# A change to a kernel

A Trainium2 kernel in Tile for eight cores. Each change is traced through the code before it is run; then its result is given, and at the end why.

## The inputs

From the reference program:

~~~python
D_MODEL = 1024
BATCH = 1
SEQ = 1024
DEPTH = 1
GRID_W = 64
CTX_LEN = 256
N_MIXERS = 2
M_HEADS = 4
M_DV = D_MODEL // M_HEADS
M_DK = M_DV // 2
M_CHUNK = 128
M_PROJ = 2 * M_HEADS * M_DK + 2 * M_HEADS * M_DV + 4 * M_HEADS
F_GROUPS = 8
F_GROUP_DIM = D_MODEL // F_GROUPS
FFN_DIM = 2816
CONV_W = 3
EPS = 1e-6
kernel_name = "hybrid_mlstm_fourier_dit_block"
_drawn_inputs = setup_float32
def setup_float32(seed: int = 0) -> dict:
    key = jax.random.key(0)
    ks = jax.random.split(key, 24)
    D, F = D_MODEL, FFN_DIM
    NA = (DEPTH + N_MIXERS - 1) // N_MIXERS
    NB = DEPTH // N_MIXERS
    nrm = jax.random.normal
    x = nrm(ks[0], (BATCH, SEQ, D), jnp.float32)
    c = nrm(ks[1], (BATCH, D), jnp.float32)
    ctx = nrm(ks[2], (BATCH, CTX_LEN, D), jnp.float32)
    c_ctx = nrm(ks[3], (D,), jnp.float32)
    ada_w = nrm(ks[4], (DEPTH, D, 6 * D), jnp.float32) * D ** -0.5
    ada_b = 0.02 * nrm(ks[5], (DEPTH, 6 * D), jnp.float32)
    pre_mix_g = 1.0 + 0.05 * nrm(ks[6], (DEPTH, D), jnp.float32)
    post_mix_g = 1.0 + 0.05 * nrm(ks[7], (DEPTH, D), jnp.float32)
    pre_ffn_g = 1.0 + 0.05 * nrm(ks[8], (DEPTH, D), jnp.float32)
    post_ffn_g = 1.0 + 0.05 * nrm(ks[9], (DEPTH, D), jnp.float32)
    ffn_up_w = nrm(ks[10], (DEPTH, D, 2 * F), jnp.float32) * D ** -0.5
    ffn_conv_w = nrm(ks[11], (DEPTH, CONV_W, F), jnp.float32) * CONV_W ** -0.5
    ffn_conv_b = 0.02 * nrm(ks[12], (DEPTH, F), jnp.float32)
    ffn_down_w = nrm(ks[13], (DEPTH, F, D), jnp.float32) * F ** -0.5
    m_in_w = nrm(ks[14], (NA, D, M_PROJ), jnp.float32) * D ** -0.5
    lin_b = 0.02 * nrm(ks[15], (NA, M_PROJ - 4 * M_HEADS), jnp.float32)
    f_base = jnp.linspace(3.0, 6.0, M_HEADS, dtype=jnp.float32)
    gn = 0.1 * nrm(ks[16], (NA, 4, M_HEADS), jnp.float32)
    gate_b = gn + jnp.stack([jnp.zeros_like(f_base), f_base, jnp.zeros_like(f_base), f_base])[None]
    m_in_b = jnp.concatenate([lin_b, gate_b.reshape(NA, 4 * M_HEADS)], axis=-1)
    m_norm_g = 1.0 + 0.05 * nrm(ks[17], (NA, M_HEADS * M_DV), jnp.float32)
    m_out_w = nrm(ks[18], (NA, M_HEADS * M_DV, D), jnp.float32) * (M_HEADS * M_DV) ** -0.5
    f_out_w = nrm(ks[19], (NB, D, D), jnp.float32) * D ** -0.5
    f_out_b = 0.02 * nrm(ks[20], (NB, D), jnp.float32)
    return {"x": x, "c": c, "ctx": ctx, "c_ctx": c_ctx,
            "ada_w": ada_w, "ada_b": ada_b,
            "pre_mix_g": pre_mix_g, "post_mix_g": post_mix_g,
            "pre_ffn_g": pre_ffn_g, "post_ffn_g": post_ffn_g,
            "ffn_up_w": ffn_up_w, "ffn_conv_w": ffn_conv_w, "ffn_conv_b": ffn_conv_b,
            "ffn_down_w": ffn_down_w,
            "m_in_w": m_in_w, "m_in_b": m_in_b, "m_norm_g": m_norm_g, "m_out_w": m_out_w,
            "f_out_w": f_out_w, "f_out_b": f_out_b}
def setup_float32(seed=0):
    import zlib
    import numpy as np
    out = dict(_drawn_inputs(seed))
    spreads = {}
    factors = {'ffn_conv_b': 7.751}
    for name, (base, spread) in spreads.items():
        noise = np.random.default_rng([zlib.crc32(name.encode()), seed]).standard_normal(out[name].shape)
        drawn = base * np.exp(spread * noise) if base else spread * noise
        out[name] = __import__('jax').numpy.asarray(drawn.astype(out[name].dtype))
    for name, factor in factors.items():
        out[name] = (out[name] * factor).astype(out[name].dtype)
    return out
def setup_inputs():
    return {k: jnp.asarray(v).astype(jnp.bfloat16) for k, v in setup_float32(0).items()}
~~~

## The kernel

This version passes the check below. Parts that the changes do not touch are left out, as marked.

~~~python
import concourse.bass as bass
from concourse import libnrt, mybir
AX = ("core_a", "core_b", "hbm")
BF = mybir.dt.bfloat16
F32 = mybir.dt.float32
ACT = mybir.ActivationFunctionType
ALU = mybir.AluOpType
AXX = mybir.AxisListType.X
EPS = 1e-6
NEG = -1e30
def input_shard_spec():
    return {
        "c": (None, AX),
        "c_ctx": (AX,),
        "ada_w": (None, AX, None),
    }
def kernel(tc, ins, outs):
    nc = tc.nc
    out = outs[0]
    V, S, G, T = nc.vector, nc.scalar, nc.gpsimd, nc.tensor
    ds = bass.ds
    pid = nc.partition_id()
    hd = pid // 2
    par = pid % 2
    partner = hd * 2 + par * (-1) + 1
    x, ctx = ins["x"], ins["ctx"]
    w_in, b_in = ins["m_in_w"], ins["m_in_b"]
    with tc.sbuf_pool(name="sb", bufs=1) as sb, tc.sbuf_pool(name="wk", bufs=4) as wk, tc.psum_pool(
        name="ps", bufs=6
    ) as psp, tc.psum_pool(name="pacc", bufs=1) as pacc:
        def ps(shape, dtype=F32):
            return psp.tile(shape, dtype, name="ps", tag="ps")
        def st(shape, dtype, name, tag=None):
            return sb.tile(shape, dtype, name=name, tag=tag or name)
        S.preload_act_table_set("natural_log_exp_and_others")
        sync_dep = mybir.DependencyInfo(mybir.DependencyClass.Sync, mybir.DependencyReason.DATA)
        def after(ins_, first):
            tc.add_manual_dep(ins_.ins, first.ins.name, sync_dep, reason="hold")
            return ins_
        c2 = st([128, 2], BF, "c2")
        G.dma_start(out=c2[:, 0:1], in_=ins["c"][0].unsqueeze(1))
        G.dma_start(out=c2[:, 1:2], in_=ins["c_ctx"][:].unsqueeze(1))
        adaw = st([128, 6144], BF, "adaw")
        nc.sync.dma_start(out=adaw[:, 0:2048], in_=ins["ada_w"][0, :, 0:2048])
        xx = [st([128, 2, 2, 1024], BF, f"xx{n}", tag=f"w{n}") for n in range(3)]
        xt = [xx[i // 2][:, 0, i % 2] for i in range(6)]
        xs = [xx[i // 2][:, 1, i % 2] for i in range(6)]
        for i in range(4):
            nc.sync.dma_start(
                out=xt[2 + i], in_=x[0, ds(128 * i + par * (512 + 128 * (3 - 2 * i)), 128), :]
            )
        for i in range(2):
            nc.sync.dma_start(out=xt[i], in_=ctx[0, ds(128 * i + par * (128 * (1 - 2 * i)), 128), :])
        vr = st([56, 128], BF, "vr")
        vr1 = st([28, 128], BF, "vr1")
        vr2 = st([88, 128], BF, "vr2")
        def rows(ap):
            return ap.rearrange("(a b) -> a b", b=128)
        S.dma_start(out=vr[0:48, :], in_=rows(ins["ada_b"][0]))
        S.dma_start(out=vr[48:56, :], in_=rows(ins["pre_mix_g"][0]))
        idf = st([128, 128], F32, "idf")
        G.memset(idf[:], 1.0)
        G.affine_select(out=idf[:], in_=idf[:], compare_op=ALU.is_equal, fill=0.0, base=0, pattern=[[-1, 128]], channel_multiplier=1)
        idb = st([128, 128], BF, "idb")
        G.tensor_copy(idb[:], idf[:])
        nidb = st([128, 128], BF, "nidb")
# ... lines 67 to 74 left out
        brow = st([1, 516], BF, "brow")
        b16 = st([1, 16], BF, "b16")
        G.dma_start(out=b16[:], in_=b_in[0:1, 3072:3088])
        G.dma_start(out=brow[:, 0:256], in_=b_in[0:1, ds(hd * 256 + 1024, 256)])
        G.dma_start(out=brow[:, 260:516], in_=b_in[0:1, ds(hd * 256 + 2048, 256)])
        G.dma_start(out=vr1[26:27, :], in_=b_in[0:1, ds(hd * 128, 128)])
        G.dma_start(out=vr1[27:28, :], in_=b_in[0:1, ds(hd * 128 + 512, 128)])
        for row, name in [(0, "pre_ffn_g"), (8, "post_mix_g"), (16, "post_ffn_g")]:
            G.dma_start(out=vr1[row : row + 8, :], in_=rows(ins[name][0]))
        G.dma_start(out=vr1[24:26, :], in_=rows(ins["m_norm_g"][0, ds(hd * 256, 256)]))
# ... lines 85 to 90 left out
        G.tensor_copy(tri[:], stk[:, ds(par, 2), :])
        G.tensor_scalar(out=msk[:], in0=tri[:], scalar1=-1.0, scalar2=-NEG, op0=ALU.add, op1=ALU.mult)
        def rsq(o, i, scale):
            G.tensor_scalar(out=o, in0=i, scalar1=scale, scalar2=EPS, op0=ALU.mult, op1=ALU.add)
            G.tensor_tensor(o, o, mhalf[:, 0 : o.shape[1]], op=ALU.pow)
        epsc = st([128, 1], F32, "epsc")
        V.memset(epsc[:], EPS)
        def rsa(o, i, scale):
            S.activation(o, i, ACT.Ln, scale=scale, bias=epsc[:])
            return S.activation(o, o, ACT.Exp, scale=-0.5)
        w3 = w_in[0].rearrange("(k p) n -> p k n", p=128)
        gw16 = st([128, 8, 16], BF, "gw16")
        wkk = st([128, 8, 128], BF, "wkk")
        wq = st([128, 8, 128], BF, "wq")
        wv = st([128, 8, 260], BF, "wv")
        wo = st([128, 8, 256], BF, "wo")
        wout = [st([128, 4, 1024], BF, f"wout{i}", tag=f"w{9 + i}") for i in range(2)]
        xr = st([128, 1024], BF, "xr")
        u3 = ins["ffn_up_w"][0].rearrange("(k p) n -> p k n", p=128)
        d3 = ins["ffn_down_w"][0].rearrange("(f p) n -> p f n", p=128)
# ... lines 111 to 114 left out
        slots = [f"w{i}" for i in (0, 1, 2, 3, 4, 5, 6, 7, 8, 9, 10, 0, 1, 2, 3, 4, 5)]
        fw = {}
        def load(n, gate=None):
            kind, q = pieces[n]
            t = st([128, 4096], BF, f"fw{n}", tag=slots[n])
            if kind == "u":
                v = t[:].rearrange("p (a k n) -> p a k n", a=2, k=8)
                d = [nc.sync.dma_start(out=v[:, a], in_=u3[:, :, a * 2816 + q * 256 : a * 2816 + q * 256 + 256]) for a in range(2)]
            else:
                v = t[:].rearrange("p (f n) -> p f n", n=1024)
                d = [
                    nc.sync.dma_start(out=v[:, 2 * h : 2 * h + 2], in_=d3[:, 4 * q + 2 * h : 4 * q + 2 * h + 2, :])
                    for h in range(2 if q < 5 else 1)
                ]
            if gate is not None:
                for i in d:
                    after(i, gate)
            fw[(kind, q)] = v
        adas = st([128, 96], F32, "adas")
        adr1 = st([128, 8, 32], F32, "adr1")
        adr2 = st([128, 8, 64], F32, "adr2")
        mx = st([128, 2], F32, "mx")
        mall = st([128, 8, 2], F32, "mall")
        stx = st([128, 258], BF, "stx")
        stall = st([128, 8, 258], BF, "stall")
        yT = st([128, 2, 512], BF, "yT")
        yall = st([128, 2, 8, 64], BF, "yall")
        fin = [st([128, 512], BF, f"fin{h}") for h in range(2)]
        fa = [st([128, 8, 512], BF, f"fa{h}") for h in range(2)]
        with tc.collective(
            replica_groups=[list(range(8))],
            shared_outs=[adr1[:], adr2[:], mall[:], stall[:], yall[:], fa[0][:], fa[1][:]],
            sems=7,
        ) as cc:
            sems = list(cc.sems)
            def bcast(o, i, **kw):
                s = sems.pop(0)
                inc = cc.remote_dma_broadcast_einops(o, i, remote_sem=s, **kw)
                cc.wait_inc(s, inc, acquire=[o])
# ... lines 154 to 160 left out
            for ct in range(16):
                T.matmul(pa[:, 2 * ct : 2 * ct + 2], lhsT=adaw[:, ct * 128 : (ct + 1) * 128], rhs=csil[:], start=True, stop=True)
            ad1 = V.tensor_copy(adas[:, 0:32], pa[:, 0:32])
            bcast(adr1[:], adas[:, 0:32], repeat="R p f -> S p R f")
            def held(**kw):
                after(nc.sync.dma_start(**kw), ad1)
            held(out=gw16[:], in_=w3[:, :, 3072:3088])
            held(out=wv[:, :, 0:256], in_=w3[:, :, ds(hd * 256 + 1024, 256)])
            held(out=wq[:], in_=w3[:, :, ds(hd * 128, 128)])
            held(out=wkk[:], in_=w3[:, :, ds(hd * 128 + 512, 128)])
            held(out=wo[:], in_=w3[:, :, ds(hd * 256 + 2048, 256)])
            held(out=adaw[:, 2048:6144], in_=ins["ada_w"][0, :, 2048:6144])
            held(out=vr2[0:66, :], in_=ins["ffn_conv_w"][0].rearrange("j (a b) -> (j a) b", b=128))
            held(out=vr2[66:88, :], in_=rows(ins["ffn_conv_b"][0]))
            wo3 = ins["m_out_w"][0].rearrange("(k p) n -> p k n", p=128)
            for i in range(2):
                held(out=wout[i][:], in_=wo3[:, 4 * i : 4 * i + 4, :])
            held(out=xr[0:64, :], in_=x[0, ds(pid * 64, 64), :])
            held(out=xr[64:128, :], in_=x[0, ds(hd * (-128) + par * 64 + 896, 64), :])
            for n in range(3):
                load(n, ad1)
            pv = ps([128, 84], BF)
            T.transpose(pv[:, 0:56], vr[:], idb[0:56, 0:56])
            vt = st([128, 84], F32, "vt")
            S.copy(vt[:, 0:56], pv[:, 0:56])
            b16v = b16[:].rearrange("p (g h) -> p g h", h=4)
            G.tensor_copy(brow[:, 256:258].unsqueeze(2), b16v[:, ds(par * 2, 2), ds(hd, 1)])
            G.tensor_copy(brow[:, 258:260].unsqueeze(2), b16v[:, ds(par * (-2) + 2, 2), ds(hd, 1)])
            pb = ps([128, 260])
            T.matmul(pb[:], lhsT=onesb[:], rhs=brow[:, 0:260], start=True, stop=True)
            bb = st([128, 260], F32, "bb")
            S.copy(bb[:], pb[:])
            def warm(n, rhs):
                p = ps([128, 512])
                for _ in range(n):
                    T.matmul(p[:, 0 : rhs.shape[1]], lhsT=idb[:], rhs=rhs, start=True, stop=True)
            warm(20, nidb[:])
            ss = st([128, 6], F32, "ss")
# ... lines 199 to 202 left out
            for n, i in enumerate(order):
                if n % 2 == 0:
                    S.activation(junk[:], xt[i], ACT.Square, accum_out=ss[:, i : i + 1])
                else:
# ... lines 207 to 209 left out
                    for q in (lo, lo + 1):
                        if lo == 0:
                            S.activation(xs[q], xt[q], ACT.Copy, scale=rs[:, q : q + 1])
                        else:
                            V.tensor_scalar_mul(xs[q], xt[q], rs[:, q : q + 1])
            ptx = [ps([128, 2, 512], BF) for _ in range(4)]
            for i in range(4):
                for k in range(8):
                    T.transpose(ptx[k // 2][:, k % 2, i * 128 : (i + 1) * 128], xs[2 + i][:, k * 128 : (k + 1) * 128], idb[:])
            ptc = [pacc.tile([128, 4, 256], BF, name="ptc", tag=f"acc{i}") for i in range(2)]
# ... lines 220 to 233 left out
            hxT = st([128, 8, 768], BF, "hxT")
            def affine(o, i, a, b, act):
                if act:
                    return S.activation(o, i, ACT.Identity, scale=a, bias=b)
                else:
                    return V.tensor_scalar(out=o, in0=i, scalar1=a, scalar2=b, op0=ALU.mult, op1=ALU.add)
# ... lines 240 to 249 left out
            vv = st([128, 6, 257], BF, "vv")
            V.memset(vv[:, :, 256:257], 1.0)
            def vmm(p, i, k):
                T.matmul(p[:], lhsT=hxT[:, k, i * 128 : (i + 1) * 128], rhs=wv[:, k, :], start=(k == 0), stop=(k == 7))
            def vevac(p, i):
                V.tensor_tensor(lz[:, :, i], p[:, 256:258], bb[:, 256:258], op=ALU.add)
                if i >= 2:
                    V.tensor_tensor(lz[:, :, 11 - i], p[:, 258:260], bb[:, 258:260], op=ALU.add)
                V.tensor_tensor(vv[:, i, 0:256], p[:, 0:256], bb[:, 0:256], op=ALU.add)
            p0, p1 = ps([128, 260]), ps([128, 260])
            for k in kk:
# ... lines 261 to 269 left out
            V.tensor_copy(vt[:, 56:84], pv1[:])
            V.tensor_scalar_mul(ng[:], vt[:, 80:82], 0.5)
            qT = st([128, 512], BF, "qT")
            kT = st([128, 768], BF, "kT")
            sg = st([128, 4, 256], F32, "sg")
            def oproj(j):
                p = ps([128, 256])
                T.matmul(p[:], lhsT=onesb[:], rhs=brow[:, 260:516], start=True, stop=False)
                for k in range(8):
                    T.matmul(p[:], lhsT=hxT[:, k, 256 + j * 128 : 384 + j * 128], rhs=wo[:, k, :], start=False, stop=(k == 7))
                return S.activation(sg[:, j, :], p[:], ACT.Tanh, scale=0.5)
# ... lines 281 to 284 left out
            with tc.issue_after(ln.ins):
                S.preload_act_table_set("exp_and_others")
            V.scalar_tensor_tensor(lf[:], in0=z, scalar=0.0, in1=lf[:], op0=ALU.min, op1=ALU.subtract)
            ex = st([128, 12], F32, "ex")
            V.memset(ex[:], 0.0)
# ... lines 290 to 309 left out
            oproj(0)
# ... lines 311 to 314 left out
            dm = st([128, 8], F32, "dm")
            def diag(d):
                pd = ps([128, 4, 128])
                for j in range(4):
                    col = 2 + j if d == 0 else 6 + j
                    T.matmul(pd[:, j, :], lhsT=ab[:, col : col + 1].to_broadcast([128, 128]), rhs=idb[:], start=True, stop=False)
                    T.matmul(pd[:, j, :], lhsT=idb[:], rhs=msk[:, 1 - d, :], start=False, stop=True)
                V.tensor_reduce(out=dm[:, 4 * d : 4 * d + 4], in_=pd[:], axis=AXX, op=ALU.max)
            diag(0)
            diag(1)
            pm = ps([128, 10])
            T.matmul(pm[:], lhsT=tm[:].to_broadcast([10, 128]), rhs=idf[0:10, 0:10], start=True, stop=True)
            pk = ps([128, 512])
            for k in range(8):
                T.matmul(pk[:], lhsT=wkk[:, k, :], rhs=hxT[:, k, 256:768], start=(k == 0), stop=(k == 7))
            S.activation(kT[:, 256:768], pk[:], ACT.Identity, bias=vt[:, 83:84])
# ... lines 331 to 334 left out
            oproj(1)
            tms = st([128, 10], F32, "tms")
            V.tensor_copy(tms[:], pm[:])
            rm = st([128, 12], F32, "rm")
            G.memset(rm[:, 0:1], 0.0)
            G.memset(rm[:, 7:8], NEG)
# ... lines 341 to 349 left out
            M = st([128, 8], F32, "M")
# ... lines 351 to 358 left out
            vt2 = st([128, 88], F32, "vt2")
            def ada_cols():
                V.tensor_reduce(out=mod[:, 16:48, :].rearrange("p a b -> p (a b)"), in_=adr2[:].rearrange("p r f -> p f r"), axis=AXX, op=ALU.add)
                V.tensor_tensor(mv[:], mod[:, 16:48, 0], vt[:, 16:48], op=ALU.add)
                V.scalar_tensor_tensor(A2[:], in0=mv[:, 16:24], scalar=1.0, in1=vt[:, 56:64], op0=ALU.add, op1=ALU.mult)
                V.tensor_tensor(pgc[:, 0, :], mv[:, 0:8], vt[:, 64:72], op=ALU.mult)
                V.tensor_tensor(pgc[:, 1, :], mv[:, 24:32], vt[:, 72:80], op=ALU.mult)
            def ada_rows():
                for a in range(2):
                    for hf in range(2):
                        p = ps([128, 4, 128])
                        for k in range(4):
                            kx = hf * 4 + k
                            T.matmul(p[:, k, :], lhsT=pgc[:, a, kx : kx + 1].to_broadcast([128, 128]), rhs=idb[:], start=True, stop=True)
                        S.copy(pgb[:, a, hf * 512 : (hf + 1) * 512], p[:].rearrange("p a b -> p (a b)"))
                p = ps([128, 88], BF)
                T.transpose(p[:], vr2[:], idb[0:88, 0:88])
                S.copy(vt2[:], p[:])
            Pall = st([128, 10, 512], BF, "Pall", tag="adaw")
            Pn = [Pall[:, i] for i in range(6)]
            Pf = [Pall[:, 6 + i] for i in range(4)]
            def brow_mm(p, j, col, d, masked):
                T.matmul(p[:, j * 128 : (j + 1) * 128], lhsT=Mb[:, col : col + 1].to_broadcast([128, 128]), rhs=nidb[:], start=True, stop=not masked)
                if masked:
                    T.matmul(p[:, j * 128 : (j + 1) * 128], lhsT=idb[:], rhs=msk[:, d, :], start=False, stop=True)
            def score(i):
                pS = ps([128, 512])
                T.matmul(pS[:], lhsT=kT[:, i * 128 : (i + 1) * 128], rhs=qT[:], start=True, stop=True)
                return pS
            def near(i, pS, p):
                lo = max(0, i - 2) * 128
                E = wk.tile([128, 512], F32, name="E", tag="E")
                S.activation(E[:, lo:], p[:, lo:], ACT.Exp, bias=a10[:, i : i + 1])
                V.tensor_tensor(Pn[i][:, lo:], pS[:, lo:], E[:, lo:], op=ALU.mult)
# ... lines 393 to 397 left out
            pkk = pacc.tile([128, 6, 128], BF, name="pkk", tag="acc0")
# ... lines 399 to 403 left out
            pa2 = ps([128, 64])
            for ct in range(32):
                T.matmul(pa2[:, 2 * ct : 2 * ct + 2], lhsT=adaw[:, (16 + ct) * 128 : (17 + ct) * 128], rhs=csil[:], start=True, stop=True)
            S.copy(adas[:, 32:96], pa2[:])
            bcast(adr2[:], adas[:, 32:96], repeat="R p f -> S p R f")
            pc = pacc.tile([128, 257], F32, name="pc", tag="acc1")
            for i in range(6):
                T.matmul(pc[:], lhsT=kw[:, i, :], rhs=vv[:, i, :], start=(i == 0), stop=(i == 5))
            sx = V.tensor_copy(stx[:, 0:257], pc[:])
            G.memset(stx[:, 257:258], 0.0)
            bcast(stall[:], stx[:], repeat="R p f -> S p R f")
            for n in range(3, 7):
                load(n, sx)
# ... lines 417 to 421 left out
            for o in range(4):
# ... lines 423 to 427 left out
                p = ps([128, 512])
# ... lines 429 to 431 left out
                E = wk.tile([128, 512], F32, name="E", tag="E")
                S.activation(E[:, :hi], p[:, :hi], ACT.Exp, bias=a10[:, 9 - o : 10 - o])
                V.tensor_tensor(Pf[o][:, :hi], pS[:, :hi], E[:, :hi], op=ALU.mult)
                if o == 2:
                    oproj(2)
# ... lines 437 to 442 left out
            E = wk.tile([128, 512], F32, name="E", tag="E")
# ... lines 444 to 446 left out
            th = oproj(3)
            sq = st([128, 4, 3], F32, "sq")
            V.memset(sq[:], 0.0)
            with tc.issue_after(th.ins):
                S.preload_act_table_set("natural_log_exp_and_others")
            t1 = st([128, 4, 256], F32, "t1", tag="hxT")
            hs = st([128, 4, 256], F32, "hs", tag="wv")
            hg = st([128, 4, 256], BF, "hg", tag="wo")
# ... lines 455 to 460 left out
            pns = []
            def absmax(r, f):
                V.scalar_tensor_tensor(r, in0=r, scalar=-1.0, in1=r, op0=ALU.mult, op1=ALU.max)
                V.tensor_tensor(r, r, f, op=ALU.max)
                V.reciprocal(r, r)
# ... lines 466 to 475 left out
            pfs = [pacc.tile([128, 257], F32, name="pf", tag=f"acc{i}") for i in range(2)] + [ps([128, 257]) for _ in range(2)]
# ... lines 477 to 486 left out
            for b in range(2):
# ... lines 488 to 491 left out
                rsa(hr[:, 2 * b : 2 * b + 2], hss[:, 2 * b : 2 * b + 2], 1.0 / 256)
            for n, j in enumerate(js):
                V.scalar_tensor_tensor(hg[:, n, :], in0=sg[:, j, :], scalar=1.0, in1=hs[:, n, :], op0=ALU.add, op1=ALU.mult)
            warm(6, hg[:, 0:2, :].rearrange("p a b -> p (a b)"))
# ... lines 496 to 506 left out
            with tc.issue_after(ya.ins):
                S.activation(junk[:], xr[:], ACT.Square, accum_out=sq[:, 3, 0:1])
            for n in range(7, 9):
                load(n, yi)
            ada_cols()
            ada_rows()
            warm(7, yT[:, 0, :])
# ... lines 514 to 516 left out
            for c, sl in enumerate(cuts):
# ... lines 518 to 526 left out
                S.activation(junk[:, sl], u[:, sl], ACT.Square, accum_out=sq[:, 1, c : c + 1])
                V.scalar_tensor_tensor(junk2[:, sl], in0=u[:, sl], scalar=2.0, in1=xr[:, sl], op0=ALU.mult, op1=ALU.mult, accum_out=sq[:, 2, c : c + 1])
            for n in range(9, 17):
                load(n)
            warm(13, yT[:, 1, :])
# ... lines 532 to 557 left out
            with tc.issue_after(af.ins):
                S.preload_act_table_set("silu_and_others")
            actT = st([128, 22, 128], BF, "actT")
            acc = [pacc.tile([128, 512], F32, name="acc", tag=f"acc{i}") for i in range(2)]
            def up(g):
                nf_ = 4 if g < 5 else 2
                pg_ = ps([128, 4, 2, 64])
                pu = ps([128, 4, 128])
                for f in range(nf_):
                    w = fw[("u", (4 * g + f) // 2)]
                    fs = slice((f % 2) * 128, (f % 2) * 128 + 128)
                    for a, o in ((1, pg_[:, f].rearrange("p r t -> p (r t)")), (0, pu[:, f])):
                        for k in range(8):
                            T.matmul(o, lhsT=w[:, a, k, fs], rhs=hx2T[:, k, :], start=(k == 0), stop=(k == 7))
                tg = wk.tile([128, 4, 2, 64], F32, name="tg", tag="E")
                for f in range(nf_):
                    ft = 4 * g + f
                    S.activation(tg[:, f], pg_[:, f], ACT.Identity, scale=vt2[:, 22 + ft : 23 + ft], bias=vt2[:, 66 + ft : 67 + ft])
                for f in range(nf_):
                    ft = 4 * g + f
                    V.scalar_tensor_tensor(tg[:, f, :, 1:64], in0=pg_[:, f, :, 0:63], scalar=vt2[:, ft : ft + 1], in1=tg[:, f, :, 1:64], op0=ALU.mult, op1=ALU.add)
                    V.scalar_tensor_tensor(tg[:, f, :, 0:63], in0=pg_[:, f, :, 1:64], scalar=vt2[:, 44 + ft : 45 + ft], in1=tg[:, f, :, 0:63], op0=ALU.mult, op1=ALU.add)
                sv = wk.tile([128, 4, 128], F32, name="sv", tag="E")
                S.activation(sv[:, 0:nf_], tg[:, 0:nf_].rearrange("p f r t -> p f (r t)"), ACT.Silu)
                V.tensor_tensor(actT[:, 4 * g : 4 * g + nf_, :], sv[:, 0:nf_], pu[:, 0:nf_], op=ALU.mult)
            def down(g):
                for f in range(4 if g < 5 else 2):
                    ft = 4 * g + f
                    for hf in range(2):
                        T.matmul(acc[hf][:], lhsT=actT[:, ft, :], rhs=fw[("d", g)][:, f, hf * 512 : (hf + 1) * 512], start=(ft == 0), stop=(ft == 21))
# ... lines 588 to 608 left out
            for arm in tc.SwitchCoreId([mybir.EngineType.Pool, mybir.EngineType.SP], n=128):
# ... lines 610 to 622 left out
                if rank == 0:
                    total = sum(bin(mask(phys(base + r), dst)).count("1") for r in range(8))
                    for hf in range(2):
                        sl = slice(hf * 512, (hf + 1) * 512)
                        cc.wait_inc(sems[hf], total, acquire=[fa[hf][:]])
                        nc.sync.dma_start(out=out[0, 0:512, sl].rearrange("(r t) n -> t r n", t=64), in_=fa[hf][0:64])
                        for i in range(4):
# ... lines 630 to 632 left out
~~~

## The check

Each version is built for the chip and then run in the instruction-level simulator with its race detector on. The run must end, and the outputs must be finite and agree with the reference within bounds. A version can fail by a data race, a semaphore race, a deadlock, NaN or inf, wrong values, a read of memory that it has not written, or a refusal by the build. The simulator fills memory that was never written with NaN and refuses most reads of bytes that still belong to an earlier tile. Tile gives a tile its slot at its first write; tiles of one tag take their slots in the order in which the code first writes them, while other ready work may be reordered; a deadlock over slots is found when the kernel is built.

## Change 1, to the kernel above

~~~diff
--- before.py
+++ after.py
@@ -17,7 +17,18 @@
 def kernel(tc, ins, outs):
     nc = tc.nc
     out = outs[0]
-    V, S, G, T = nc.vector, nc.scalar, nc.gpsimd, nc.tensor
+    class Ordered:
+        def __init__(self, engine):
+            self.engine = engine
+        def __getattr__(self, name):
+            call = getattr(self.engine, name)
+            def run(*args, **kw):
+                done = call(*args, **kw)
+                if hasattr(done, "ins"):
+                    tc.keep_in_program_order(done)
+                return done
+            return run
+    V, S, G, T, Y = (Ordered(e) for e in (nc.vector, nc.scalar, nc.gpsimd, nc.tensor, nc.sync))
     ds = bass.ds
     pid = nc.partition_id()
     hd = pid // 2
@@ -41,16 +52,16 @@
         G.dma_start(out=c2[:, 0:1], in_=ins["c"][0].unsqueeze(1))
         G.dma_start(out=c2[:, 1:2], in_=ins["c_ctx"][:].unsqueeze(1))
         adaw = st([128, 6144], BF, "adaw")
-        nc.sync.dma_start(out=adaw[:, 0:2048], in_=ins["ada_w"][0, :, 0:2048])
+        Y.dma_start(out=adaw[:, 0:2048], in_=ins["ada_w"][0, :, 0:2048])
         xx = [st([128, 2, 2, 1024], BF, f"xx{n}", tag=f"w{n}") for n in range(3)]
         xt = [xx[i // 2][:, 0, i % 2] for i in range(6)]
         xs = [xx[i // 2][:, 1, i % 2] for i in range(6)]
         for i in range(4):
-            nc.sync.dma_start(
+            Y.dma_start(
                 out=xt[2 + i], in_=x[0, ds(128 * i + par * (512 + 128 * (3 - 2 * i)), 128), :]
             )
         for i in range(2):
-            nc.sync.dma_start(out=xt[i], in_=ctx[0, ds(128 * i + par * (128 * (1 - 2 * i)), 128), :])
+            Y.dma_start(out=xt[i], in_=ctx[0, ds(128 * i + par * (128 * (1 - 2 * i)), 128), :])
         vr = st([56, 128], BF, "vr")
         vr1 = st([28, 128], BF, "vr1")
         vr2 = st([88, 128], BF, "vr2")
@@ -58,6 +69,16 @@
             return ap.rearrange("(a b) -> a b", b=128)
         S.dma_start(out=vr[0:48, :], in_=rows(ins["ada_b"][0]))
         S.dma_start(out=vr[48:56, :], in_=rows(ins["pre_mix_g"][0]))
+        brow = st([1, 516], BF, "brow")
+        b16 = st([1, 16], BF, "b16")
+        Y.dma_start(out=b16[:], in_=b_in[0:1, 3072:3088])
+        Y.dma_start(out=brow[:, 0:256], in_=b_in[0:1, ds(hd * 256 + 1024, 256)])
+        Y.dma_start(out=brow[:, 260:516], in_=b_in[0:1, ds(hd * 256 + 2048, 256)])
+        Y.dma_start(out=vr1[26:27, :], in_=b_in[0:1, ds(hd * 128, 128)])
+        Y.dma_start(out=vr1[27:28, :], in_=b_in[0:1, ds(hd * 128 + 512, 128)])
+        for row, name in [(0, "pre_ffn_g"), (8, "post_mix_g"), (16, "post_ffn_g")]:
+            Y.dma_start(out=vr1[row : row + 8, :], in_=rows(ins[name][0]))
+        Y.dma_start(out=vr1[24:26, :], in_=rows(ins["m_norm_g"][0, ds(hd * 256, 256)]))
         idf = st([128, 128], F32, "idf")
         G.memset(idf[:], 1.0)
         G.affine_select(out=idf[:], in_=idf[:], compare_op=ALU.is_equal, fill=0.0, base=0, pattern=[[-1, 128]], channel_multiplier=1)
@@ -72,16 +93,6 @@
         G.memset(mhalf[:], -0.5)
         stk = st([128, 3, 128], F32, "stk")
         V.memset(stk[:], 1.0)
-        brow = st([1, 516], BF, "brow")
-        b16 = st([1, 16], BF, "b16")
-        G.dma_start(out=b16[:], in_=b_in[0:1, 3072:3088])
-        G.dma_start(out=brow[:, 0:256], in_=b_in[0:1, ds(hd * 256 + 1024, 256)])
-        G.dma_start(out=brow[:, 260:516], in_=b_in[0:1, ds(hd * 256 + 2048, 256)])
-        G.dma_start(out=vr1[26:27, :], in_=b_in[0:1, ds(hd * 128, 128)])
-        G.dma_start(out=vr1[27:28, :], in_=b_in[0:1, ds(hd * 128 + 512, 128)])
-        for row, name in [(0, "pre_ffn_g"), (8, "post_mix_g"), (16, "post_ffn_g")]:
-            G.dma_start(out=vr1[row : row + 8, :], in_=rows(ins[name][0]))
-        G.dma_start(out=vr1[24:26, :], in_=rows(ins["m_norm_g"][0, ds(hd * 256, 256)]))
         for a in range(3):
             sgn = 1 if a != 1 else -1
             G.affine_select(out=stk[:, a, :], in_=stk[:, a, :], compare_op=ALU.is_ge, fill=0.0, base=0, pattern=[[sgn, 128]], channel_multiplier=-sgn)
@@ -90,6 +101,15 @@
         G.tensor_scalar_mul(nidb[:], idf[:], -1.0)
         G.tensor_copy(tri[:], stk[:, ds(par, 2), :])
         G.tensor_scalar(out=msk[:], in0=tri[:], scalar1=-1.0, scalar2=-NEG, op0=ALU.add, op1=ALU.mult)
+        vv = st([128, 6, 257], BF, "vv")
+        V.memset(vv[:, :, 256:257], 1.0)
+        ex = st([128, 12], F32, "ex")
+        V.memset(ex[:], 0.0)
+        rm = st([128, 12], F32, "rm")
+        V.memset(rm[:, 0:1], 0.0)
+        V.memset(rm[:, 7:8], NEG)
+        sq = st([128, 4, 3], F32, "sq")
+        V.memset(sq[:], 0.0)
         def rsq(o, i, scale):
             G.tensor_scalar(out=o, in0=i, scalar1=scale, scalar2=EPS, op0=ALU.mult, op1=ALU.add)
             G.tensor_tensor(o, o, mhalf[:, 0 : o.shape[1]], op=ALU.pow)
@@ -119,11 +139,11 @@
             t = st([128, 4096], BF, f"fw{n}", tag=slots[n])
             if kind == "u":
                 v = t[:].rearrange("p (a k n) -> p a k n", a=2, k=8)
-                d = [nc.sync.dma_start(out=v[:, a], in_=u3[:, :, a * 2816 + q * 256 : a * 2816 + q * 256 + 256]) for a in range(2)]
+                d = [Y.dma_start(out=v[:, a], in_=u3[:, :, a * 2816 + q * 256 : a * 2816 + q * 256 + 256]) for a in range(2)]
             else:
                 v = t[:].rearrange("p (f n) -> p f n", n=1024)
                 d = [
-                    nc.sync.dma_start(out=v[:, 2 * h : 2 * h + 2], in_=d3[:, 4 * q + 2 * h : 4 * q + 2 * h + 2, :])
+                    Y.dma_start(out=v[:, 2 * h : 2 * h + 2], in_=d3[:, 4 * q + 2 * h : 4 * q + 2 * h + 2, :])
                     for h in range(2 if q < 5 else 1)
                 ]
             if gate is not None:
@@ -139,6 +159,7 @@
         stall = st([128, 8, 258], BF, "stall")
         yT = st([128, 2, 512], BF, "yT")
         yall = st([128, 2, 8, 64], BF, "yall")
+        V.memset(stx[:, 257:258], 0.0)
         fin = [st([128, 512], BF, f"fin{h}") for h in range(2)]
         fa = [st([128, 8, 512], BF, f"fa{h}") for h in range(2)]
         with tc.collective(
@@ -160,41 +181,39 @@
             pa = ps([128, 32])
             for ct in range(16):
                 T.matmul(pa[:, 2 * ct : 2 * ct + 2], lhsT=adaw[:, ct * 128 : (ct + 1) * 128], rhs=csil[:], start=True, stop=True)
+            b16v = b16[:].rearrange("p (g h) -> p g h", h=4)
+            G.tensor_copy(brow[:, 256:258].unsqueeze(2), b16v[:, ds(par * 2, 2), ds(hd, 1)])
+            G.tensor_copy(brow[:, 258:260].unsqueeze(2), b16v[:, ds(par * (-2) + 2, 2), ds(hd, 1)])
             ad1 = V.tensor_copy(adas[:, 0:32], pa[:, 0:32])
             bcast(adr1[:], adas[:, 0:32], repeat="R p f -> S p R f")
             def held(**kw):
-                after(nc.sync.dma_start(**kw), ad1)
+                after(Y.dma_start(**kw), ad1)
             held(out=gw16[:], in_=w3[:, :, 3072:3088])
             held(out=wv[:, :, 0:256], in_=w3[:, :, ds(hd * 256 + 1024, 256)])
             held(out=wq[:], in_=w3[:, :, ds(hd * 128, 128)])
             held(out=wkk[:], in_=w3[:, :, ds(hd * 128 + 512, 128)])
             held(out=wo[:], in_=w3[:, :, ds(hd * 256 + 2048, 256)])
-            held(out=adaw[:, 2048:6144], in_=ins["ada_w"][0, :, 2048:6144])
             held(out=vr2[0:66, :], in_=ins["ffn_conv_w"][0].rearrange("j (a b) -> (j a) b", b=128))
             held(out=vr2[66:88, :], in_=rows(ins["ffn_conv_b"][0]))
             wo3 = ins["m_out_w"][0].rearrange("(k p) n -> p k n", p=128)
             for i in range(2):
                 held(out=wout[i][:], in_=wo3[:, 4 * i : 4 * i + 4, :])
+            held(out=adaw[:, 2048:6144], in_=ins["ada_w"][0, :, 2048:6144])
             held(out=xr[0:64, :], in_=x[0, ds(pid * 64, 64), :])
             held(out=xr[64:128, :], in_=x[0, ds(hd * (-128) + par * 64 + 896, 64), :])
             for n in range(3):
                 load(n, ad1)
-            pv = ps([128, 84], BF)
-            T.transpose(pv[:, 0:56], vr[:], idb[0:56, 0:56])
+            pv = pacc.tile([128, 56], BF, name="pv", tag="acc0")
+            T.transpose(pv[:], vr[:], idb[0:56, 0:56])
             vt = st([128, 84], F32, "vt")
-            S.copy(vt[:, 0:56], pv[:, 0:56])
-            b16v = b16[:].rearrange("p (g h) -> p g h", h=4)
-            G.tensor_copy(brow[:, 256:258].unsqueeze(2), b16v[:, ds(par * 2, 2), ds(hd, 1)])
-            G.tensor_copy(brow[:, 258:260].unsqueeze(2), b16v[:, ds(par * (-2) + 2, 2), ds(hd, 1)])
-            pb = ps([128, 260])
+            pb = pacc.tile([128, 260], F32, name="pb", tag="acc1")
             T.matmul(pb[:], lhsT=onesb[:], rhs=brow[:, 0:260], start=True, stop=True)
             bb = st([128, 260], F32, "bb")
-            S.copy(bb[:], pb[:])
             def warm(n, rhs):
                 p = ps([128, 512])
                 for _ in range(n):
                     T.matmul(p[:, 0 : rhs.shape[1]], lhsT=idb[:], rhs=rhs, start=True, stop=True)
-            warm(20, nidb[:])
+            warm(24, nidb[:])
             ss = st([128, 6], F32, "ss")
             rs = st([128, 6], F32, "rs")
             junk = st([128, 1024], BF, "junk")
@@ -212,6 +231,8 @@
                             S.activation(xs[q], xt[q], ACT.Copy, scale=rs[:, q : q + 1])
                         else:
                             V.tensor_scalar_mul(xs[q], xt[q], rs[:, q : q + 1])
+            S.copy(vt[:, 0:56], pv[:])
+            S.copy(bb[:], pb[:])
             ptx = [ps([128, 2, 512], BF) for _ in range(4)]
             for i in range(4):
                 for k in range(8):
@@ -247,8 +268,6 @@
                 affine(hxT[:, k, 0:256], ptc[k // 4][:, k % 4, :], A1[:, k, 1:2], B1[:, k, 1:2], k // 4)
             lz = st([128, 2, 10], F32, "lz")
             li, z = lz[:, 0], lz[:, 1]
-            vv = st([128, 6, 257], BF, "vv")
-            V.memset(vv[:, :, 256:257], 1.0)
             def vmm(p, i, k):
                 T.matmul(p[:], lhsT=hxT[:, k, i * 128 : (i + 1) * 128], rhs=wv[:, k, :], start=(k == 0), stop=(k == 7))
             def vevac(p, i):
@@ -256,6 +275,8 @@
                 if i >= 2:
                     V.tensor_tensor(lz[:, :, 11 - i], p[:, 258:260], bb[:, 258:260], op=ALU.add)
                 V.tensor_tensor(vv[:, i, 0:256], p[:, 0:256], bb[:, 0:256], op=ALU.add)
+            V.tensor_copy(vt[:, 56:84], pv1[:])
+            V.tensor_scalar_mul(ng[:], vt[:, 80:82], 0.5)
             p0, p1 = ps([128, 260]), ps([128, 260])
             for k in kk:
                 vmm(p0, 2, k)
@@ -267,8 +288,6 @@
                 for k in range(8):
                     vmm(p0, i, k)
                 vevac(p0, i)
-            V.tensor_copy(vt[:, 56:84], pv1[:])
-            V.tensor_scalar_mul(ng[:], vt[:, 80:82], 0.5)
             qT = st([128, 512], BF, "qT")
             kT = st([128, 768], BF, "kT")
             sg = st([128, 4, 256], F32, "sg")
@@ -282,11 +301,8 @@
             V.scalar_tensor_tensor(lf[:], in0=z, scalar=-1.0, in1=z, op0=ALU.mult, op1=ALU.max)
             S.activation(lf[:], lf[:], ACT.Exp, scale=-1.0)
             ln = S.activation(lf[:], lf[:], ACT.Ln, bias=1.0)
-            with tc.issue_after(ln.ins):
-                S.preload_act_table_set("exp_and_others")
+            S.preload_act_table_set("exp_and_others")
             V.scalar_tensor_tensor(lf[:], in0=z, scalar=0.0, in1=lf[:], op0=ALU.min, op1=ALU.subtract)
-            ex = st([128, 12], F32, "ex")
-            V.memset(ex[:], 0.0)
             V.tensor_tensor_scan(ex[:, 1:7], onesf[:, 0:6], lf[:, 0:6], 0.0, ALU.mult, ALU.add)
             V.tensor_tensor_scan(ex[:, 8:12], onesf[:, 0:4], lf[:, 6:10], 0.0, ALU.mult, ALU.add)
             pq = ps([128, 512])
@@ -307,7 +323,10 @@
             V.tensor_copy(ab[:], a10[:])
             abf = st([128, 10], F32, "abf")
             V.tensor_copy(abf[:], ab[:])
-            oproj(0)
+            pk = ps([128, 512])
+            for k in range(8):
+                T.matmul(pk[:], lhsT=wkk[:, k, :], rhs=hxT[:, k, 256:768], start=(k == 0), stop=(k == 7))
+            S.activation(kT[:, 256:768], pk[:], ACT.Identity, bias=vt[:, 83:84])
             pt = ps([10, 128])
             T.transpose(pt[:], abf[:], idf[:])
             tm = st([10, 1], F32, "tm")
@@ -322,22 +341,16 @@
                 V.tensor_reduce(out=dm[:, 4 * d : 4 * d + 4], in_=pd[:], axis=AXX, op=ALU.max)
             diag(0)
             diag(1)
-            pm = ps([128, 10])
-            T.matmul(pm[:], lhsT=tm[:].to_broadcast([10, 128]), rhs=idf[0:10, 0:10], start=True, stop=True)
-            pk = ps([128, 512])
-            for k in range(8):
-                T.matmul(pk[:], lhsT=wkk[:, k, :], rhs=hxT[:, k, 256:768], start=(k == 0), stop=(k == 7))
-            S.activation(kT[:, 256:768], pk[:], ACT.Identity, bias=vt[:, 83:84])
             pkc = ps([128, 256])
             for k in range(8):
                 T.matmul(pkc[:], lhsT=wkk[:, k, :], rhs=hxT[:, k, 0:256], start=(k == 0), stop=(k == 7))
             S.activation(kT[:, 0:256], pkc[:], ACT.Identity, bias=vt[:, 83:84])
-            oproj(1)
+            pm = ps([128, 10])
+            T.matmul(pm[:], lhsT=tm[:].to_broadcast([10, 128]), rhs=idf[0:10, 0:10], start=True, stop=True)
+            oproj(3)
+            oproj(2)
             tms = st([128, 10], F32, "tms")
             V.tensor_copy(tms[:], pm[:])
-            rm = st([128, 12], F32, "rm")
-            G.memset(rm[:, 0:1], 0.0)
-            G.memset(rm[:, 7:8], NEG)
             V.tensor_tensor_scan(rm[:, 1:7], tms[:, 0:6], tms[:, 0:6], 0.0, ALU.max, ALU.max)
             V.tensor_tensor_scan(rm[:, 8:12], tms[:, 6:10], tms[:, 6:10], NEG, ALU.max, ALU.max)
             V.tensor_tensor(mx[:, 0:1], Gs[:, 10:11], rm[:, 6:7], op=ALU.add)
@@ -363,20 +376,15 @@
                 V.scalar_tensor_tensor(A2[:], in0=mv[:, 16:24], scalar=1.0, in1=vt[:, 56:64], op0=ALU.add, op1=ALU.mult)
                 V.tensor_tensor(pgc[:, 0, :], mv[:, 0:8], vt[:, 64:72], op=ALU.mult)
                 V.tensor_tensor(pgc[:, 1, :], mv[:, 24:32], vt[:, 72:80], op=ALU.mult)
-            def ada_rows():
-                for a in range(2):
-                    for hf in range(2):
-                        p = ps([128, 4, 128])
-                        for k in range(4):
-                            kx = hf * 4 + k
-                            T.matmul(p[:, k, :], lhsT=pgc[:, a, kx : kx + 1].to_broadcast([128, 128]), rhs=idb[:], start=True, stop=True)
-                        S.copy(pgb[:, a, hf * 512 : (hf + 1) * 512], p[:].rearrange("p a b -> p (a b)"))
-                p = ps([128, 88], BF)
-                T.transpose(p[:], vr2[:], idb[0:88, 0:88])
-                S.copy(vt2[:], p[:])
-            Pall = st([128, 10, 512], BF, "Pall", tag="adaw")
-            Pn = [Pall[:, i] for i in range(6)]
-            Pf = [Pall[:, 6 + i] for i in range(4)]
+            def ada_rows(a):
+                for hf in range(2):
+                    p = ps([128, 4, 128])
+                    for k in range(4):
+                        kx = hf * 4 + k
+                        T.matmul(p[:, k, :], lhsT=pgc[:, a, kx : kx + 1].to_broadcast([128, 128]), rhs=idb[:], start=True, stop=True)
+                    S.copy(pgb[:, a, hf * 512 : (hf + 1) * 512], p[:].rearrange("p a b -> p (a b)"))
+            Pn = [fa[0][:, i, :] for i in range(6)]
+            Pf = [fa[1][:, i, :] for i in range(4)]
             def brow_mm(p, j, col, d, masked):
                 T.matmul(p[:, j * 128 : (j + 1) * 128], lhsT=Mb[:, col : col + 1].to_broadcast([128, 128]), rhs=nidb[:], start=True, stop=not masked)
                 if masked:
@@ -401,19 +409,14 @@
             kw = st([128, 6, 128], BF, "kw")
             for i in range(6):
                 V.tensor_scalar_mul(kw[:, i, :], pkk[:, i, :], ws[:, i : i + 1])
-            pa2 = ps([128, 64])
-            for ct in range(32):
-                T.matmul(pa2[:, 2 * ct : 2 * ct + 2], lhsT=adaw[:, (16 + ct) * 128 : (17 + ct) * 128], rhs=csil[:], start=True, stop=True)
-            S.copy(adas[:, 32:96], pa2[:])
-            bcast(adr2[:], adas[:, 32:96], repeat="R p f -> S p R f")
-            pc = pacc.tile([128, 257], F32, name="pc", tag="acc1")
-            for i in range(6):
-                T.matmul(pc[:], lhsT=kw[:, i, :], rhs=vv[:, i, :], start=(i == 0), stop=(i == 5))
-            sx = V.tensor_copy(stx[:, 0:257], pc[:])
-            G.memset(stx[:, 257:258], 0.0)
-            bcast(stall[:], stx[:], repeat="R p f -> S p R f")
-            for n in range(3, 7):
-                load(n, sx)
+            def state():
+                pc = pacc.tile([128, 257], F32, name="pc", tag="acc1")
+                for i in range(6):
+                    T.matmul(pc[:], lhsT=kw[:, i, :], rhs=vv[:, i, :], start=(i == 0), stop=(i == 5))
+                sx = V.tensor_copy(stx[:, 0:257], pc[:])
+                bcast(stall[:], stx[:], repeat="R p f -> S p R f")
+                for n in range(3, 7):
+                    load(n, sx)
             min_ = st([128, 2], F32, "min_")
             G.tensor_copy(min_[:], mall[:, ds(partner, 1), :].squeeze(1))
             G.tensor_scalar(out=Mb[:, 4:8], in0=M[:, 4:8], scalar1=min_[:, 0:1], scalar2=None, op0=ALU.max)
@@ -425,6 +428,8 @@
                 for j in range(o, 4):
                     brow_mm(p, j, j, 0, j == o)
                 near(2 + o, pS, p)
+                if o == 0:
+                    state()
                 p = ps([128, 512])
                 for j in range(o + 1):
                     brow_mm(p, j, 7 - j, 1, j == o)
@@ -432,8 +437,6 @@
                 E = wk.tile([128, 512], F32, name="E", tag="E")
                 S.activation(E[:, :hi], p[:, :hi], ACT.Exp, bias=a10[:, 9 - o : 10 - o])
                 V.tensor_tensor(Pf[o][:, :hi], pS[:, :hi], E[:, :hi], op=ALU.mult)
-                if o == 2:
-                    oproj(2)
                 if o == 1:
                     V.tensor_tensor(mt[:], Gs[:, 2:10], Mb[:], op=ALU.add)
                     S.activation(fl[:], mt[:], ACT.Exp, scale=-1.0)
@@ -444,14 +447,9 @@
             S.activation(E[:], p[:], ACT.Exp, bias=min_[:, 0:1])
             qb = st([128, 512], BF, "qb")
             V.tensor_tensor(qb[:], qT[:], E[:], op=ALU.mult)
-            th = oproj(3)
-            sq = st([128, 4, 3], F32, "sq")
-            V.memset(sq[:], 0.0)
-            with tc.issue_after(th.ins):
-                S.preload_act_table_set("natural_log_exp_and_others")
-            t1 = st([128, 4, 256], F32, "t1", tag="hxT")
+            t1 = fa[1][:, 4:8, :].bitcast(F32)
             hs = st([128, 4, 256], F32, "hs", tag="wv")
-            hg = st([128, 4, 256], BF, "hg", tag="wo")
+            hg = st([128, 4, 256], BF, "hg", tag="wq")
             hj = st([128, 256], BF, "hj")
             hss = st([128, 4], F32, "hss")
             hr = st([128, 4], F32, "hr")
@@ -489,10 +487,17 @@
                     j = js[n]
                     V.scalar_tensor_tensor(hs[:, n, :], in0=pfs[n][:, 0:256], scalar=rn[:, 4 + n : 5 + n], in1=t1[:, j, :], op0=ALU.mult, op1=ALU.add)
                     S.activation(hj[:], hs[:, n, :], ACT.Square, accum_out=hss[:, n : n + 1])
-                rsa(hr[:, 2 * b : 2 * b + 2], hss[:, 2 * b : 2 * b + 2], 1.0 / 256)
+                rsq(hr[:, 2 * b : 2 * b + 2], hss[:, 2 * b : 2 * b + 2], 1.0 / 256)
+                if b == 0:
+                    oproj(1)
+                    oproj(0)
             for n, j in enumerate(js):
                 V.scalar_tensor_tensor(hg[:, n, :], in0=sg[:, j, :], scalar=1.0, in1=hs[:, n, :], op0=ALU.add, op1=ALU.mult)
-            warm(6, hg[:, 0:2, :].rearrange("p a b -> p (a b)"))
+            pa2 = ps([128, 64])
+            for ct in range(32):
+                T.matmul(pa2[:, 2 * ct : 2 * ct + 2], lhsT=adaw[:, (16 + ct) * 128 : (17 + ct) * 128], rhs=csil[:], start=True, stop=True)
+            S.copy(adas[:, 32:96], pa2[:])
+            bcast(adr2[:], adas[:, 32:96], repeat="R p f -> S p R f")
             py = [ps([128, 512], BF) for _ in range(2)]
             for n, j in enumerate(js):
                 if n % 2:
@@ -504,13 +509,13 @@
             yi = V.tensor_scalar_mul(yT[:, 0, :], py[0][:], ng[:, 0:1])
             ya = S.activation(yT[:, 1, :], py[1][:], ACT.Copy, scale=ng[:, 1:2])
             bcast(yall[:], yT[:], rearrange="R p c (S t) -> S p c R t")
-            with tc.issue_after(ya.ins):
-                S.activation(junk[:], xr[:], ACT.Square, accum_out=sq[:, 3, 0:1])
+            S.activation(junk[:], xr[:], ACT.Square, accum_out=sq[:, 3, 0:1])
+            S.preload_act_table_set("natural_log_exp_and_others")
             for n in range(7, 9):
                 load(n, yi)
+            warm(8, yT[:, 0, :])
             ada_cols()
-            ada_rows()
-            warm(7, yT[:, 0, :])
+            ada_rows(0)
             u = st([128, 1024], F32, "u", tag="hxT")
             x1 = st([128, 1024], F32, "x1", tag="sg")
             cuts = (slice(0, 512), slice(512, 896), slice(896, 1024))
@@ -524,11 +529,24 @@
                         n += 1
                 S.activation(junk[:, sl], p[:], ACT.Square, accum_out=sq[:, 0, c : c + 1])
                 V.tensor_tensor(u[:, sl], p[:], pgb[:, 0, sl], op=ALU.mult)
-                S.activation(junk[:, sl], u[:, sl], ACT.Square, accum_out=sq[:, 1, c : c + 1])
                 V.scalar_tensor_tensor(junk2[:, sl], in0=u[:, sl], scalar=2.0, in1=xr[:, sl], op0=ALU.mult, op1=ALU.mult, accum_out=sq[:, 2, c : c + 1])
+                if c == 0:
+                    S.activation(junk[:, sl], u[:, sl], ACT.Square, accum_out=sq[:, 1, c : c + 1])
+            S.activation(junk[:, cuts[1]], u[:, cuts[1]], ACT.Square, accum_out=sq[:, 1, 1:2])
+            V.scalar_tensor_tensor(junk2[:, cuts[2]], in0=u[:, cuts[2]], scalar=1.0, in1=u[:, cuts[2]], op0=ALU.mult, op1=ALU.mult, accum_out=sq[:, 1, 2:3])
             for n in range(9, 17):
                 load(n)
-            warm(13, yT[:, 1, :])
+            warm(6, yT[:, 1, :])
+            pg2 = []
+            for hf in range(2):
+                p = ps([128, 4, 128])
+                for k in range(4):
+                    kx = hf * 4 + k
+                    T.matmul(p[:, k, :], lhsT=pgc[:, 1, kx : kx + 1].to_broadcast([128, 128]), rhs=idb[:], start=True, stop=True)
+                pg2.append(p)
+            pvt = ps([128, 88], BF)
+            T.transpose(pvt[:], vr2[:], idb[0:88, 0:88])
+            warm(8, yT[:, 1, :])
             sm = st([128, 4], F32, "sm")
             V.tensor_reduce(out=sm[:], in_=sq[:], axis=AXX, op=ALU.add)
             r1 = st([128, 1], F32, "r1")
@@ -555,8 +573,10 @@
                 for k in range(4):
                     kx = 4 * hf + k
                     af = affine(hx2T[:, kx, :], ph[:, k, :], A2[:, kx : kx + 1], mv[:, 8 + kx : 9 + kx], hf)
-            with tc.issue_after(af.ins):
-                S.preload_act_table_set("silu_and_others")
+            S.preload_act_table_set("silu_and_others")
+            for hf in range(2):
+                S.copy(pgb[:, 1, hf * 512 : (hf + 1) * 512], pg2[hf][:].rearrange("p a b -> p (a b)"))
+            S.copy(vt2[:], pvt[:])
             actT = st([128, 22, 128], BF, "actT")
             acc = [pacc.tile([128, 512], F32, name="acc", tag=f"acc{i}") for i in range(2)]
             def up(g):
~~~

### Trace

1. Inventory, in diff order.
 - `Ordered` wraps V, S, G, T and new Y (sync); each call that returns `.ins` goes to `tc.keep_in_program_order`.
 - Bias and gain DMAs (brow, b16, vr1) move from G to Y, earlier.
 - Memsets of `vv[:,:,256:257]`, `ex`, `rm`, `sq`, `stx[:,257:258]` move up; those of `rm` and `stx` also go from G onto V.
 - `adaw[:,2048:6144]` load moves after wout.
 - `pv`, `pb` go from tag ps to acc0/acc1; their S copies go below the xs loop.
 - `vt[:,56:84]` and `ng` move ahead of the V projection; `pk` precedes `pt`; `oproj` order is 3, 2, then late 1, 0.
 - Pall (tag adaw) goes; Pn lives in fa[0][:,0:6], Pf in fa[1][:,0:4], t1 in fa[1][:,4:8] as F32. hg goes from tag wo to wq.
 - adr2 broadcast moves after hg; stall broadcast enters `state()` at o == 0.
 - `rsa(hr…)` becomes `rsq`. `ada_rows(a)` is split; pg2 and pvt are evacuated after hx2T. One sq sum goes to V.

2. `Ordered`: does any caller lose its result? `run` returns `done`, so `after(Y.dma_start(**kw), ad1)` still has `.ins`, as do `sx`, `yi` and `ad1`. `preload_act_table_set` passes through whatever it returns. The remaining question is whether strict order plus slots makes a cycle; steps 3 to 6 walk it.

3. Y queue: adaw first part, x, ctx, biases, held loads, load 0..2 (tags w0..w2, shared with xx), then 3..6, 7, 8, 9..16. The held loads wait on ad1, which needs pa, csil and adaw[:,0:2048], all issued earlier. Load 0 waits for xx[0] to be released, that is for the ptc transposes; these need xs, rs and idb, nothing later on Y. `adaw[:,2048:6144]` sits before load 0. Loads 9 and 10 wait for wout's readers, the u matmuls. Load 11 (w0) waits for piece 0's reader on T. The order of `pieces` is left out, but what T needs first is loaded first in the tags w0..w10. Behind load 16 on Y only the output DMAs remain.

4. Early PSUM. T order: pa, pv (acc0), pb (acc1), warm, ptx (4 ps), ptc (acc0, acc1). ptc[0]'s first write waits for `S.copy(vt[:, 0:56], pv[:])`, which on S follows the Squares and `S.activation(xs[q]…)`. Those need DMA data and rs, never a T result later than pv. No cycle. vt[:,0:56] and bb are written before the printed affine and vevac readers. pb reads `brow[:, 0:260]`: 0:256 comes from DMA, 256:258 and 258:260 from the two G copies, now above it. vr1 rows 0..23, 24..25, 26 and 27 are all still loaded.

5. Is `pv1` defined before `V.tensor_copy(vt[:, 56:84], pv1[:])` in its new place? Its creation is not printed. The hidden lines passed over by the move are 261 to 266, six lines, and the projection itself (second vmm, two vevacs, loop header, new p0, given the hunk contexts) accounts for them; so its creation most naturally lies earlier. `ng` likewise. Not a shown fault.

6. Middle ps tiles, six slots. T: pk, pt, pd0, pd1, pkc, pm, then oproj(3) takes pk's slot (S evacuates it with `bias=vt[:, 83:84]`, already written), and oproj(2) takes pt's (V's tm reduction, before diag). V order tm, dm, dm, tms matches T's order pt, pd, pd, pm. No inversion. At pfs: two in acc, two in ps; pns are four at most, reduced into t1 before the b loop as its reader `in1=t1[:, j, :]` requires. Then oproj(1) and oproj(0) at b == 0 find four of six slots free while pfs[2:4] wait for b == 1. Their Tanh depends on T only. All four sg slices exist before the hg loop.

7. Late ps tiles: pg2 holds two, pvt one, from before warm(8) until S copies after `affine(hx2T…)`. Three slots stay for warm and the ph tiles. Two ph and a warm fit. Lines 532 to 557 are partly unseen, but any in-turn use of three slots proceeds. vt2 is written before `up`, and pgb[:,1] before the printed tail code following `down`.

8. fa as scratch while remote cores write it: can core B's fin land in A's fa[0] while A still reads Pn? The send of fin comes from the FFN on B, which reads x1, built from u, built from yall. yall is acquired with the full increment from `bcast(yall[:], yT[:], rearrange="R p c (S t) -> S p c R t")`, in which every R sends to every S. A sends yT after yi and ya, which read py, which T transposes from hg scaled by hr; hg needs hs, hs needs t1 and pfs, and t1 needs pns. So every A read of Pn, Pf and t1 precedes A's yT send, and that precedes B's fin. Ordered across cores by the yall semaphore. Within A, Tile tracks the tiles.

9. Shapes: `fa[1][:, 4:8, :]` is 4×512 BF = 4096 B, as F32 4×256; this matches `t1[:, j, :]`. Pf rows 0..3 do not overlap rows 4..7. Pn[i][:, lo:] and Pf[o][:, :hi] write the same ranges as before, so reads of written columns are unchanged.

10. Tags. hg is 4·256·2 = 2048 B, wq 8·128·2 = 2048 B; wq's reader is pq, long before. wo stays live for the late oproj. hs in wv: wv's last vmm is done. u in hxT comes after oproj(0). adaw has no printed successor now, so no first write waits for its release by the late pa2. Space does not grow.

11. Semaphores: pops are adr1, mall, stall, adr2, yall on all eight cores alike; seven minus five leaves `sems[0]` and `sems[1]` for fa. Each has a separate wait. The adr2 send precedes the yT send everywhere, and `ada_cols` comes after it. No core waits for something that a peer sends only after that core's wait.

12. Values and engines. `rsq` on GpSimd touches only SBUF (hr, hss, mhalf), which suits the Trainium skill's PSUM page, where GpSimd cannot access PSUM. mhalf's width is unseen; the slice `0 : o.shape[1]` implies more than one column. (ss/1024-style sums unchanged.) sq[:,1,·]: c = 0 on S in the loop, column 1 on S after, column 2 on V as 1·u·u over 896:1024; zeros preset. rm columns 0 and 7 and stx column 257 are set before the scans and the send. Tanh, Exp and Square run before the natural-log preload; Ln comes only later.

13. Weighing: no printed line yields a fault. The riskiest new access is the scratch use of fa, closed by the yall broadcast and its full wait. What remains is unseen lines (pv1, ps counts in 532 to 557) and the builder's ordering call. The forecast is a pass.

Verdict before the run: it passes the check (chance of passing: 82 in 100).

### Result

The version passed the check.

## Why change 1 passed

A near version deadlocked:

~~~text
concourse.bass_interp.DeadlockException: Deadlock detected!
Tile Pall_591 (needed by I-601, InstTensorTensor from kernel.py::26) is waiting for a slot of tag 'adaw' of pool 'sb' (bufs=1); all of that tag's slots are held by adaw_117.
If the tiles on a line above must be live at the same time, raise bufs= for their tag or give some of them another tag.
Core 0, ins I-606, InstTensorTensor from kernel.py::26 deadlocked waiting for instruction I-601, InstTensorTensor from kernel.py::26 to start in instruction I-606
Core 0, ins I-615, InstTensorScalarPtr from kernel.py::26 deadlocked waiting for instruction I-606, InstTensorTensor from kernel.py::26 to start in instruction I-615
[cut]
~~~

From that version to this one:

~~~diff
--- before.py
+++ after.py
@@ -276,4 +276,6 @@
                     V.tensor_tensor(lz[:, :, 11 - i], p[:, 258:260], bb[:, 258:260], op=ALU.add)
                 V.tensor_tensor(vv[:, i, 0:256], p[:, 0:256], bb[:, 0:256], op=ALU.add)
+            V.tensor_copy(vt[:, 56:84], pv1[:])
+            V.tensor_scalar_mul(ng[:], vt[:, 80:82], 0.5)
             p0, p1 = ps([128, 260]), ps([128, 260])
             for k in kk:
@@ -287,6 +289,4 @@
                     vmm(p0, i, k)
                 vevac(p0, i)
-            V.tensor_copy(vt[:, 56:84], pv1[:])
-            V.tensor_scalar_mul(ng[:], vt[:, 80:82], 0.5)
             qT = st([128, 512], BF, "qT")
             kT = st([128, 768], BF, "kT")
@@ -384,7 +384,6 @@
                         T.matmul(p[:, k, :], lhsT=pgc[:, a, kx : kx + 1].to_broadcast([128, 128]), rhs=idb[:], start=True, stop=True)
                     S.copy(pgb[:, a, hf * 512 : (hf + 1) * 512], p[:].rearrange("p a b -> p (a b)"))
-            Pall = st([128, 10, 512], BF, "Pall", tag="adaw")
-            Pn = [Pall[:, i] for i in range(6)]
-            Pf = [Pall[:, 6 + i] for i in range(4)]
+            Pn = [fa[0][:, i, :] for i in range(6)]
+            Pf = [fa[1][:, i, :] for i in range(4)]
             def brow_mm(p, j, col, d, masked):
                 T.matmul(p[:, j * 128 : (j + 1) * 128], lhsT=Mb[:, col : col + 1].to_broadcast([128, 128]), rhs=nidb[:], start=True, stop=not masked)
@@ -449,7 +448,7 @@
             qb = st([128, 512], BF, "qb")
             V.tensor_tensor(qb[:], qT[:], E[:], op=ALU.mult)
-            t1 = st([128, 4, 256], F32, "t1", tag="hxT")
+            t1 = fa[1][:, 4:8, :].bitcast(F32)
             hs = st([128, 4, 256], F32, "hs", tag="wv")
-            hg = st([128, 4, 256], BF, "hg", tag="wo")
+            hg = st([128, 4, 256], BF, "hg", tag="wq")
             hj = st([128, 256], BF, "hj")
             hss = st([128, 4], F32, "hss")
~~~

The riskiest move is taking the `pa2` matmuls, which read `adaw`, from before the score loop to after the `hg` loop. With one buffer per tag, anything first written under tag `adaw` before those matmuls would, if they depend on it, wait for a release that sits behind its own consumers. In this version nothing does: `Pn = [fa[0][:, i, :] for i in range(6)]` and `Pf = [fa[1][:, i, :] for i in range(4)]` replace the tile that used that tag.

The near version kept `Pall` on tag `adaw`. Its message says Pall_591, needed by the vector tensor-tensor I-601, waits for that tag's only slot, held by adaw_117. The cycle: the `Pn` write needs the slot, the slot waits for `pa2`, and `pa2` stands on the in-order tensor queue behind the score loop, whose `ps` tiles `pS` are released only by that write and by the vector work held up behind it.

The same diff moves `t1` off `hxT` and `hg` off `wo`. `t1` would likely meet the same rule, because the late `oproj(1)` and `oproj(0)` still read `hxT` after `t1` is written. `hg` on `wo` would only wait: its first write comes after both in the code, and neither depends on it. `wq` is free by then.

The scratch use of `fa` is safe from peers: a peer's final data depends on `yall`, which needs this core's `yT`, sent after its `Pn`, `Pf` and `t1` reads.

On a chip. No chip run of this version is shown, and a pass in the simulator leaves that open.

The trace in hindsight. The forecast was right. Step 10 holds the deciding fact: `adaw` "has no printed successor now", and it also covers `hg` on `wq`; `t1` leaving `hxT` is listed in step 1 and sized in step 9, but its slot conflict is not argued. Step 8 closes the cross-core use of `fa`. Step 5 rests on left-out lines: where `pv1` is written is not printed; the pass settles it. Step 7 rests partly on lines left out around the `ph` tiles; the pass settles that no slot cycle arises there. Step 12 guesses the width of `mhalf`. Recounted: `hg` takes 4·256·2 = 2048 B and `wq` 8·128·2 = 2048 B, as written. Step 5 miscounts: line 261 is printed in the diff, so the hidden lines are 262 to 266, five lines, which the five items it names fill exactly. The last sentence of step 12 is false as worded: `Square` also runs after that preload, in the loop over `cuts`, `rsa` holds an `Exp` beside its `Ln`, and an `Ln` on `lf` runs much earlier. Neither slip changes the forecast.

To carry over. When a tile's last reader is moved later and engines are kept in program order, check every tile that reuses its tag with bufs=1: its first write must not come before that reader if the reader depends on it.
